# A change to a kernel

A Trainium2 kernel in Tile. Each change is traced through the code before it is run; then its result is given, and at the end why.

## The inputs

From the reference program:

~~~python
D_MODEL = 1024
BATCH = 1
SEQ = 2048
DEPTH = 1
CHUNK = 64
N_LEFT_CHUNKS = 8
A_HEADS = 8
A_HEAD_DIM = 64
A_WIDTH = A_HEADS * A_HEAD_DIM
REL_CLIP = 128
R_HEADS = 8
R_KEY_DIM = 64
R_VAL_DIM = 128
R_QK_WIDTH = R_HEADS * R_KEY_DIM
R_V_WIDTH = R_HEADS * R_VAL_DIM
ROPE_BASE = 10000.0
NORM_EPS = 1e-6
GN_EPS = 1e-5
NEG_INF = -1e30
IN_SPLITS = (A_WIDTH, A_WIDTH, A_WIDTH, A_WIDTH, R_QK_WIDTH, R_QK_WIDTH, R_V_WIDTH, R_V_WIDTH, D_MODEL, D_MODEL)
IN_WIDTH = 4 * A_WIDTH + 2 * R_QK_WIDTH + 2 * R_V_WIDTH + 2 * D_MODEL
kernel_name = "hybrid_chunk_attn_retention_gated"
_drawn_inputs = setup_inputs
def setup_inputs(seed: int = 0) -> dict:
    key = jax.random.key(seed)
    ks = jax.random.split(key, 10)
    x = jax.random.normal(ks[0], (BATCH, SEQ, D_MODEL), jnp.float32)
    norm_gain = 1.0 + 0.01 * jax.random.normal(ks[1], (DEPTH, D_MODEL), jnp.float32)
    w_in = jax.random.normal(ks[2], (DEPTH, D_MODEL, IN_WIDTH), jnp.float32) * D_MODEL ** -0.5
    rel_bias = 0.5 * jax.random.normal(ks[3], (DEPTH, A_HEADS, 2 * REL_CLIP + 1), jnp.float32)
    gn_gain = 1.0 + 0.01 * jax.random.normal(ks[4], (DEPTH, R_V_WIDTH), jnp.float32)
    w_out_attn = jax.random.normal(ks[5], (DEPTH, A_WIDTH, D_MODEL), jnp.float32) * A_WIDTH ** -0.5
    w_out_ret = jax.random.normal(ks[6], (DEPTH, R_V_WIDTH, D_MODEL), jnp.float32) * R_V_WIDTH ** -0.5
    w_out = jax.random.normal(ks[7], (DEPTH, D_MODEL, D_MODEL), jnp.float32) * D_MODEL ** -0.5
    final_gain = 1.0 + 0.01 * jax.random.normal(ks[8], (D_MODEL,), jnp.float32)
    return {"x": x, "norm_gain": norm_gain, "w_in": w_in, "rel_bias": rel_bias,
            "gn_gain": gn_gain, "w_out_attn": w_out_attn, "w_out_ret": w_out_ret,
            "w_out": w_out, "final_gain": final_gain}
def setup_inputs(seed=0):
    import zlib
    import numpy as np
    out = dict(_drawn_inputs(seed))
    spreads = {}
    factors = {'norm_gain': 7.951, 'rel_bias': 5.108, 'gn_gain': 8.0, 'final_gain': 5.996}
    for name, (base, spread) in spreads.items():
        noise = np.random.default_rng([zlib.crc32(name.encode()), seed]).standard_normal(out[name].shape)
        drawn = base * np.exp(spread * noise) if base else spread * noise
        out[name] = __import__('jax').numpy.asarray(drawn.astype(out[name].dtype))
    for name, factor in factors.items():
        out[name] = (out[name] * factor).astype(out[name].dtype)
    return out
~~~

## The kernel

This version passes the check below. Parts that the changes do not touch are left out, as marked.

~~~python
from collections import deque
from contextlib import ExitStack
import numpy as np
import concourse.bass as bass
import concourse.tile as tile
from concourse import mybir
from concourse._compat import with_exitstack
from concourse.masks import make_identity
F32 = mybir.dt.float32
F32R = mybir.dt.float32r
BF16 = mybir.dt.bfloat16
I32 = mybir.dt.int32
AF = mybir.ActivationFunctionType
ALU = mybir.AluOpType
AX = mybir.AxisListType
PSUM = bass.MemoryType.PSUM
DRAM = bass.MemoryType.DRAM
P = 128
SEQ = 2048
DM = 1024
CHUNK = 64
HEADS = 8
HD = 64
DV = 128
B = 512
NB = SEQ // B
T = 256
WIN = 640
ROPE_BASE = 10000.0
NORM_EPS = 1e-6
GN_EPS = 1e-5
MASK = 1e30
RSQRT_MAGIC = 1597463007.0
C_QA, C_KA, C_VA, C_GA = 0, 512, 1024, 1536
C_QR, C_KR, C_VR, C_GR = 2048, 2560, 3072, 4096
C_MA, C_MR = 5120, 6144
ORDERS = {"p": (0, 4, 1, 2, 3, 5, 6), "g": (0, 1, 3, 2, 4, 5, 6)}
ORDERS["h"] = (0, 5, 1, 2, 4, 3, 6)
ORDERS["f"] = LAST = (0, 3, 1, 2, 4, 5, 6)
ORDERS["s"], ORDERS["o"], ORDERS["l"] = (0, 4, 3, 1, 2, 5, 6), (0, 4, 1, 2, 3, 5, 6), (0, 4, 1, 2, 5, 6, 3)
AHEAD = 3
PARTS = 8
RAWS = 3
SUMS = 3
# ... lines 45 to 51 stand in the diff
ATT_FILLS = (1.0, 1.0)
PV_LAG = 3
RET_FILLS = (1.9, 2.2)
ROT_LATE = 10
PUT = 6
RAW_LEADS = (9, 8)
ROW_LEADS = (8, 7, 6, 5)
TR_LATER = 16
YR_0 = (2, 10, 1)
YR_1 = (102, 15, 2)
ONE = 31
@with_exitstack
def hybrid_kernel(
    ctx: ExitStack,
    tc: tile.TileContext,
    x: bass.AP,
    norm_gain: bass.AP,
    w_in: bass.AP,
    rel_rev: bass.AP,
    gn_gain: bass.AP,
    w_out_attn: bass.AP,
    w_out_ret: bass.AP,
    w_out: bass.AP,
    final_gain: bass.AP,
    rot_k: bass.AP,
    rot_q: bass.AP,
    dmask: bass.AP,
    kdecay: bass.AP,
    onehot: bass.AP,
    out: bass.AP,
):
    nc = tc.nc
    gammas = [1.0 - 2.0 ** (-5.0 - h) for h in range(HEADS)]
    const = ctx.enter_context(tc.tile_pool(name="const", bufs=1))
    res = ctx.enter_context(tc.tile_pool(name="res", bufs=1))
    wp = ctx.enter_context(tc.tile_pool(name="wp", bufs=1))
    small = ctx.enter_context(tc.tile_pool(name="small", bufs=4))
    ps_acc = ctx.enter_context(tc.tile_pool(name="ps_acc", bufs=4, space=PSUM))
    dram = ctx.enter_context(tc.tile_pool(name="dram", bufs=1, space=DRAM))
    phase = [None]
    epool, xpool = [None], [None]
    def r32(ap):
        return ap.bitcast(F32)
    def ACC(name):
        return ps_acc.tile([P, 512], F32, tag="acc", name=name)
    def C(name, dt=F32):
        return wp.tile([P, 512], dt, tag="c", bufs=CS, name=name)
    def E(name, dt=F32, shape=(P, 512)):
        return epool[0].tile(list(shape), dt, tag="e", name=name)
    def TR(name):
        return xpool[0].tile([P, 512], F32, tag="tr", name=name)
    def D(name, shape, dt=F32):
        return dram.tile(list(shape), dt, name=name)
    def open_phase(name, e_bufs, tr_bufs=0):
        st = ExitStack()
        phase[0] = st
        epool[0] = st.enter_context(tc.tile_pool(name=f"e_{name}", bufs=e_bufs, reuse_waits="tile"))
        if tr_bufs:
            xpool[0] = st.enter_context(
                tc.tile_pool(name=f"tr_{name}", bufs=tr_bufs, space=PSUM, reuse_waits="tile")
            )
        return st
    class Ordered:
        def __init__(self, engine):
            self.engine = engine
        def __getattr__(self, name):
            op = getattr(self.engine, name)
            def call(*a, **k):
                return tc.keep_in_program_order(op(*a, **k))
            return call
    strict = [True]
    class Sometimes(Ordered):
        def __getattr__(self, name):
            return super().__getattr__(name) if strict[0] else getattr(self.engine, name)
    pe, act, dve, pool = Ordered(nc.tensor), Sometimes(nc.scalar), Sometimes(nc.vector), Sometimes(nc.gpsimd)
    dma = Ordered(nc.sync).dma_start
    ident = const.tile([P, P], F32, name="ident")
    make_identity(nc, ident)
    gn = const.tile([P, HEADS], F32, name="gn")
    ng = const.tile([P, 8], F32, name="ng")
    NOH = 2 * ONE + 1
    ohr = const.tile([P, NOH], F32R, name="ohr")
    R = [
        [res.tile([P, 4, B], F32R, tag=f"r{m}{n}", name=f"r{m}{n}") for n in range(2)]
        for m in range(7)
    ]
    cscr = [D(f"cs_{m}", [4, P, B]) for m in range(7)]
    qascr = [[D(f"qas_{p}_{b}", [P, 2, 2, T], F32R) for b in range(NB)] for p in range(4)]
    kascr = [[D(f"kas_{h}_{b}", [P, B], F32R) for b in range(NB)] for h in range(HEADS)]
    vascr = [[D(f"vas_{h}_{b}", [P, B], F32R) for b in range(NB)] for h in range(HEADS)]
# ... lines 142 to 145 left out
    uascr = [[D(f"uas_{p}_{b}", [P, B]) for b in range(NB)] for p in range(4)]
    oascr = [[D(f"oas_{p}_{b}", [P, B]) for b in range(NB)] for p in range(4)]
    urscr = [[D(f"urs_{h}_{b}", [P, B]) for b in range(NB)] for h in range(HEADS)]
    orscr = [[D(f"ors_{p}_{b}", [2, P, B]) for b in range(NB)] for p in range(4)]
    yrscr = [D(f"yrs_{h}", [P, B]) for h in range(HEADS)]
    mascr = [[D(f"mas_{d}_{b}", [P, B]) for b in range(NB)] for d in range(8)]
    mrscr = [[D(f"mrs_{d}_{b}", [P, B]) for b in range(NB)] for d in range(8)]
    tascr = [[D(f"tas_{d}_{b}", [P, B]) for b in range(NB)] for d in range(8)]
    mxscr = [D(f"mxs_{b}", [8, P, B]) for b in range(NB)]
# ... lines 155 to 157 left out
    rsscr = [D(f"rss_{s}", [32, B]) for s in range(2)]
# ... lines 159 to 170 left out
        for _ in range(3):
# ... lines 172 to 189 left out
    def later(n, fn):
        order[0] += 1
        deferred.append((steps[0] + n, order[0], fn, free[0]))
        deferred.sort(key=lambda e: e[:2])
    def emit(at=0):
        _, _, fn, was = deferred.pop(at)
# ... lines 196 to 198 left out
    def put(lag, dst, src):
        later(lag, lambda: dma(dst, src))
    def soon(n, fn):
        later(n, fn) if ahead[0] else fn()
    def flush():
        while at := [n for n, e in enumerate(deferred) if not e[3]]:
            emit(at[0])
    class Chunk:
        def __init__(self, job, c):
            self.job, self.c = job, c
            self.raw, self.parts, self.b = None, {}, None
            self.ps, self.started, self.done, self.got = {}, set(), set(), {}
        def load(self, js=None):
            self.raw = self.raw or []
            for j in range(self.job.kh) if js is None else js:
                raw = wp.tile([P, 4, T], F32, tag="raw", bufs=RAWS, name=f"raw_{self.job.name}_{self.c}_{j}")
                (dma if self.job.resident else act.dma_start)(raw, self.job.stream(self.c, j))
                self.raw.append(raw)
        def half(self, j, c):
            if self.job.paired[self.c]:
                return self.raw[j].rearrange("p k (i h c) -> p k h i c", i=4, h=2)[:, :, c]
            return self.raw[j][:, :, c * P:(c + 1) * P]
        def shaped(self, t):
            return t.rearrange("p k (i c) -> p k i c", i=4) if self.job.paired[self.c] else t
        def make(self, key, src, eng):
            name = f"{self.job.name}_{self.c}_{key}"
# ... lines 225 to 228 left out
            self.parts[key] = ws
        def matmuls(self, o, ws, rs, start, stop):
            for k in range(4):
                mm = lambda a, b, first, last: pe.matmul(
                    o, a[:, k, :], b[:, k, :], start=first, stop=last, skip_group_check=True
# ... lines 234 to 245 left out
    SUM_AT = {
# ... lines 247 to 249 left out
        "first": {0: ("t1",), 3: ("t2",), 2: ("t3",), 5: ("t4",)},
# ... lines 251 to 257 left out
    class Strassen(Chunk):
# ... lines 259 to 261 left out
        def sum(self, dst, one, two, ring=None):
# ... lines 263 to 272 left out
        def before(self):
# ... lines 274 to 276 left out
            for k, q in enumerate(((1, 1), (1, 0), (0, 1), (0, 0)) if last else ((0, 0), (1, 1), (1, 0), (0, 1))):
                later(1 + 3 * k, lambda q=q: load(q))
        def sums(self, n):
            if self.b is None and len(self.raw or ()) == 2:
                self.b = {f"b{j + 1}{c + 1}": self.half(j, c) for j in range(2) for c in range(2)}
            for s in SUMS_OF:
                if s[0] in SUM_AT[self.job.orders[self.c] if strict[0] else "loose"].get(n, ()):
# ... lines 284 to 293 left out
        def product(self, n):
# ... lines 295 to 297 left out
            first = bank not in self.started
            self.started.add(bank)
            if self.c == len(job.chunks) - 1 and job.name == "out" and n == 3:
                yield from self.ending(o, self.parts.pop(n), R[m])
                return
            yield from self.matmuls(o, self.parts.pop(n), R[m], first, True)
# ... lines 304 to 332 left out
        def ending(self, o, ws, rs):
            os = o[:, 0:T], ACC("ps_out_end")[:, 0:T]
            for h in range(2):
                cs = slice(T * h, T * h + T)
                for k in range(4):
                    for n, (i, j) in enumerate(((0, 0), (0, 1), (1, 0))):
                        pe.matmul(
                            os[h], ws[i][:, k, :], rs[j][:, k, cs],
                            start=h == 1 and k + n == 0, stop=k == 3 and n == 2, skip_group_check=True,
# ... lines 342 to 356 left out
    class Rows(Strassen):
# ... lines 358 to 386 left out
        def prepare(self, at):
# ... lines 388 to 397 left out
            self.parts[at] = wh, wl
            *dsts, half = self.SUMS_AFTER.get(2 * ORDERS["g"].index(n) + kk, (0,))
            for dst in dsts:
                self.made(dst, half)
        def product(self, at):
            n, kk = at
            m, _, bank = PRODUCTS[n]
            wh, wl = self.parts.pop(at)
            for side in self.sides:
                o = side.bank(bank)
                first = bank not in side.started and kk == 0
                for k in range(2):
                    for t in range(2):
                        tok = slice((2 * side.a + t) * P, (2 * side.a + t + 1) * P)
                        rh, rl = (R[m][i][:, 2 * kk + k, tok] for i in range(2))
                        for q, (r, w) in enumerate(((rh, wh), (rh, wl), (rl, wh))):
                            pe.matmul(
                                o[:, t * T:(t + 1) * T], r, w[:, k, :],
                                start=first and k + t + q == 0, stop=kk == 1 and k + t + q == 4,
                                skip_group_check=True,
# ... lines 418 to 425 left out
    class Plain(Chunk):
        def at(self, n):
            kh = self.job.kh
            return n // (2 * kh), n // kh % 2, n % kh
        def prepare(self, n):
            c, i, j = self.at(n)
            if i == 0:
                self.make((c, j), self.half(j, c), dve)
        def product(self, n):
            job = self.job
            c, i, j = self.at(n)
            ws = self.parts[c, j] if i == 0 else self.parts.pop((c, j))
            o = self.bank((c, i))
            yield from self.matmuls(o, ws, R[job.resident[i, j]], j == 0, j == job.kh - 1)
            if j == job.kh - 1:
# ... lines 441 to 444 left out
    class Front(Chunk):
        def prepare(self, n):
# ... lines 447 to 450 left out
            ws = [R[m][part][:, slot, :].rearrange("p (k c) -> p k c", k=4) for part in range(2)]
# ... lines 452 to 454 left out
            self.parts[j, c] = ws
        def product(self, n):
            i, j, c = n
            o = self.bank((i, c))
            yield from self.matmuls(o, self.parts[j, c], R[((0, 1), (6, 2))[i][j]], j == 0, j == 1)
            if j:
                self.job.epilogue(self.c, i, c, o, True)
    class Job:
        def __init__(self, name, n, stream, epilogue, lo_pool=(), kh=2, resident=None, before=None, front=0, rows=()):
            self.name, self.kh, self.stream, self.epilogue = name, kh, stream, epilogue
            self.resident, self.lo_pool, self.before, self.front = resident, lo_pool, before, front
            self.paired = [False] * n
            self.when = 0 if not resident else 2 * (kh - 1)
            self.lead = 1 if not resident else kh
# ... lines 469 to 471 left out
            per = range(4 * kh) if resident else ORDERS[name[0]]
# ... lines 473 to 477 left out
            if name == "p1":
                self.orders[:2] = "first", "second"
# ... lines 480 to 505 left out
    def dense(jobs):
        chunks = [ch for job in jobs for ch in job.chunks]
        following = dict(zip(chunks, chunks[1:]))
        starts = [k for k, (job, ch, n) in enumerate(seq) if isinstance(ch, Plain) and ch.at(n)[2] == 0]
        count, begins = {}, {}
        for at, (job, ch, n) in enumerate(seq):
            if isinstance(ch, Strassen):
                begins.setdefault(ch, at)
        sooner = {at - lead: (ch, [j]) for ch, at in begins.items()
                  for j, lead in enumerate(ROW_LEADS if isinstance(ch, Rows) else RAW_LEADS)}
        one, two_, three = jobs[2].chunks[:3]
# ... lines 517 to 520 left out
        at = begins[one]
        sooner[at - 8], sooner[at - 5] = (one, [0]), (one, [1])
        first_out = jobs[-1].chunks[0]
        at = begins[first_out]
# ... lines 525 to 527 left out
        operands = {begins[ch] - 2: ch for ch in begins if ch.job.before}
        for at, (job, ch, n) in enumerate(seq):
            free[0] = job.name[0] == "g"
            count[ch] = count.get(ch, 0) + 1
# ... lines 532 to 546 left out
            for fn in hooks.get((job.name, ch.c, n), ()):
# ... lines 548 to 575 left out
    def start_up():
# ... lines 577 to 582 left out
        left, right = slice(0, P), slice(P, T)
# ... lines 584 to 586 left out
        def rows(xs, tok, t):
            for f in range(2):
                (act.dma_start if f and not tok else dma)(
                    xs[t][f], x[0, tok + t * P:tok + (t + 1) * P, 512 * f:512 * f + 512]
                )
        def quarter(c, key):
            j, h = int(key[1]) - 1, int(key[2]) - 1
            dma(ch[c].b[key], w_cols(w_in, jobs[0].cols[c], 2, j)[:, :, h * P:(h + 1) * P])
# ... lines 595 to 622 left out
        lower = epool[0].tile([P, 4, T], F32, tag="late", bufs=2, name="lower")
        ch[1].b.update({"b21": lower[:, :, left], "b22": lower[:, :, right]})
# ... lines 625 to 628 left out
        one = small.tile([P, 1], F32, tag="one", bufs=1, name="one")
# ... lines 630 to 634 left out
        rows(xb, B, 0)
        rows(xb, B, 1)
        for c in range(2):
            quarter(c, "b21")
            quarter(c, "b22")
            rows(xb, B, 2 + c)
# ... lines 641 to 739 left out
    def second_half(at):
        ss = small.tile([P, 8, 2], F32, tag="ss8", bufs=1, name="ss8")
        rs = small.tile([P, 8], F32, tag="rs8", bufs=1, name="rs8")
        def norm(t):
            xs = [E(f"xn_{t}_{f}") for f in range(2)]
            for f in range(2):
                dma(xs[f], x[0, 2 * B + t * P:2 * B + (t + 1) * P, 512 * f:512 * f + 512])
# ... lines 747 to 758 left out
        def piece(k):
            tiles = {}
            def fetch(i, f):
                a = tiles[i, f] = E(f"xs_{k}_{i}_{f}", shape=(P, 4, P))
                rows = x[0, (2 + i) * B:(3 + i) * B, 512 * f + k * P:512 * f + (k + 1) * P]
                dma(a, rows.rearrange("(t p) c -> p t c", p=P))
# ... lines 765 to 779 left out
            def first():
# ... lines 781 to 802 left out
            later(26, first)
# ... lines 804 to 807 left out
    def refill(m, k, src, lag):
        wh, wl = R[m][0][:, k, :], R[m][1][:, k, :]
        dma(r32(wl), src)
# ... lines 811 to 813 left out
        m, at = PRODUCTS[n][0], LAST.index(n)
# ... lines 815 to 826 left out
    def two(name, shape=(P, 512)):
# ... lines 828 to 839 left out
    def ep_ka(cc, b, j, src, ps):
        p = 2 * cc + j
        def go():
            kh, kl = two(f"ka_{b}_{p}")
            act.copy(kh, src)
            def rest():
                dve.tensor_tensor(kl, src, r32(kh), ALU.subtract)
                for i in range(2):
                    put(PUT, r32(kascr[2 * p + i][b][0:64, :]), r32(kh[64 * i:64 * i + 64, :]))
                    put(PUT, r32(kascr[2 * p + i][b][64:128, :]), r32(kl[64 * i:64 * i + 64, :]))
# ... lines 850 to 857 left out
    def ep_va(cc, b, j, src, ps, a):
        parts = src.rearrange("p (t q u d) -> p q u t d", t=2, q=2, u=2)
        vt = []
        def high(q):
            vt.append(E(f"vat_{b}_{a}_{j}_{q}", F32R, (P, 2, 2, P)))
            act.copy(vt[q][:, :, :, 0:HD], parts[:, q])
        def low(q):
            dve.tensor_tensor(vt[q][:, :, :, HD:P], parts[:, q], r32(vt[q][:, :, :, 0:HD]), ALU.subtract)
# ... lines 866 to 872 left out
    def load_tables(kind, cc, b):
        two_ = (rot_k[cc], kdecay[cc]) if kind == "k" else (rot_q[0, cc], rot_q[1, cc])
        tables[kind, cc, b] = [E(f"cs_{kind}_{cc}_{b}_{n}") for n in range(2)]
        for t, src in zip(tables[kind, cc, b], two_):
            dma(t, src[:, b * B:(b + 1) * B])
    firsts = {}
    def ep_rotated(kind):
        def epilogue(cc, b, j, src, ps):
# ... lines 881 to 884 left out
            j0, a0 = firsts.pop((kind, cc, b))
            xs = [a, a0] if j0 else [a0, a]
# ... lines 887 to 893 left out
            def both(n):
                dve.tensor_tensor(xs[n], xs[n], ts[n], ALU.add if n else ALU.subtract)
            late = 0 if b % 2 else ROT_LATE
            for n in range(2):
                later(late + 1 + n, lambda n=n: cross(n))
                later(late + 3 + 2 * n, lambda n=n: own(n))
                later(late + 4 + 2 * n, lambda n=n: both(n))
# ... lines 901 to 976 left out
    def projection(name, s, kinds, lo_pool=(), front=0):
        rows = [c for c, (col, _, _) in enumerate(kinds) if col in (C_VA, C_VR)]
        cols = [col + (2 * T if c in rows else T) * cc for c, (col, _, cc) in enumerate(kinds)]
        def epilogue(c, i, j, src, ps, *a):
            kinds[c][1](kinds[c][2], 2 * s + i, j, src, ps, *a)
        for c, (col, _, cc) in enumerate(kinds):
# ... lines 983 to 988 left out
        job.paired = [col in (C_KR, C_QR) for col, _, _ in kinds]
# ... lines 990 to 1003 left out
    def finish_yr(h, b, m, lead, hold=0):
        a, u, r = (E(f"{n}_{h}_{b}") for n in ("yr", "yv", "rb"))
        dma(a, orscr[h // 2][b][h % 2])
        dma(u, urscr[h][b])
        dma(r, rsscr[b // 2][8 * b + h].rearrange("(o d) -> o d", o=1).broadcast_to([P, B]))
# ... lines 1009 to 1016 left out
        at = max(lead + 5, hold - steps[0])
# ... lines 1018 to 1022 left out
    def before_ba(s):
        def load(c, i, j):
            d, b = 2 * c + j, 2 * s + i
            g = C(f"ga_{d}_{b}")
            dma(g, mascr[d][b])
# ... lines 1028 to 1034 left out
    def before_br(s):
        def load(c, i, j):
            d, b = 2 * c + j, 2 * s + i
            g, ta = C(f"gr_{d}_{b}"), C(f"ta_{d}_{b}")
            dma(g, mrscr[d][b])
            dma(ta, tascr[d][b])
# ... lines 1041 to 1050 left out
    def fill_wo(k):
        a = {}
        for i, j in ((0, 0), (1, 0), (1, 1), (0, 1)):
            a[i, j] = E(f"wo_{i}_{j}_{k}")
            row = (4 * j + k) * P
            dma(a[i, j], w_out[0, row:row + P, 512 * i:512 * i + 512])
# ... lines 1057 to 1064 left out
            dve.tensor_tensor(s2, s3, a[1, 1], ALU.add)
        def rest():
            dve.tensor_tensor(s4, a[0, 1], s2, ALU.subtract)
            place(1, a[0, 1])
            dve.tensor_tensor(a[1, 0], a[1, 0], a[1, 1], ALU.add)
            place(3, a[1, 0])
        later(10, sums)
        later(13, rest)
    def place_wo(m, first, every):
        for k in range(4):
            def low(k=k):
                dve.tensor_tensor(R[m][1][:, k, :], wo[m, k], r32(R[m][0][:, k, :]), ALU.subtract)
            later(first + every * k, lambda k=k: act.copy(R[m][0][:, k, :], wo[m, k]))
            later(first + every * k + 2, low)
    def mx_stream(c, j):
        b, u = c // 2, c % 2
        return mxscr[b][4 * j:4 * j + 4, :, T * u:T * u + T].rearrange("k p t -> p k t")
    rows_out, tiny = {}, []
    def before_out(c, i, j):
        t = 2 * c + j
        xr, fg = E(f"xr_{t}_{i}"), E(f"fg_{t}_{i}")
        dma(xr, x[0, t * P:(t + 1) * P, 512 * i:512 * i + 512])
        dma(
            fg, final_gain[512 * i:512 * i + 512].rearrange("(o d) -> o d", o=1).broadcast_to([P, 512]),
        )
        return xr, fg
    def ep_out(c, i, j, src, ps, half=None):
        t = 2 * c + j
        got = jobs[-1].chunks[c].got
        xr, fg = whole = got[i, j]
        if half is not None:
            xr, fg = (a[:, T * half:T * half + T] for a in whole)
        if c not in rows_out:
            rows_out[c] = ({}, small.tile([P, 2, 3], F32, tag="fs", bufs=3, name=f"fs_{c}"))
        tiles, fs = rows_out[c]
        last = c == SEQ // T - 1
        def added():
            dve.scalar_tensor_tensor(xr, src, 0.25, xr, ALU.mult, ALU.add)
            later(1, squares)
        def squares():
            junk = E(f"jk_{t}_{i}_{half or 0}", BF16)[:, 0:xr.shape[-1]]
            at = 2 if half == 0 else i
            act.activation(junk, xr, AF.Square, scale=DM ** -0.5, accum_out=fs[:, j, at:at + 1])
            pool.tensor_tensor(fg, xr, fg, ALU.mult)
            if half == 0:
                later(1, lambda: dve.tensor_tensor(fs[:, j, 1:2], fs[:, j, 1:2], fs[:, j, 2:3], ALU.add))
                return
            tiles[j, i] = whole[1]
            if len(tiles) == 4:
                finish()
        def finish():
            if not tiny:
                tiny.append(TR("tiny"))
            y = tiny[0][:, 0:2]
            r, tmp, v = (small.tile([P, 2], F32, tag=f"f{n}", bufs=2, name=f"f{n}_{c}") for n in "rtv")
            def first():
                dve.scalar_tensor_tensor(v, fs[:, :, 0], NORM_EPS, fs[:, :, 1], ALU.add, ALU.add)
                act.activation(tmp, v, AF.Sqrt)
            def scaled(j, f):
                a, w = tiles[j, f], r[:, j:j + 1]
                if last and not j:
                    dve.tensor_scalar(a, a, w, None, ALU.mult)
                elif last and f:
                    pool.tensor_scalar(a, a, w, 1.0, ALU.mult, ALU.mult)
                else:
                    act.mul(a, a, w)
                dst = out[0, (2 * c + j) * P:(2 * c + j + 1) * P, 512 * f:512 * f + 512]
                if last:
                    (act.dma_start if j else dma)(dst, a)
                else:
                    put(4, dst, a)
            later(3, first)
            later(5, lambda: refine(v, y, tmp, r))
            for k in range(4):
                later(7 + k, lambda k=k: scaled(k // 2, k % 2))
        added() if ps else later(1, added)
    def attention(s, sbp, ps_wide):
        ATT_FILL = ATT_FILLS[s]
        wide = ps_wide.tile([P, 1536], F32, tag="wide", name="wide")
        po = ps_wide.tile([P, 512], F32, tag="po", name="po")
# ... lines 1145 to 1154 stand in the diff
        def load_vs(h, b):
            if s and b == 2:
                load_v(h, 1)
            load_v(h, b)
        def load_q(h, b, un):
            q = E(f"qa_{h}_{b}_{un}", F32R, (P, 2, T))
            rows = qascr[h // 2][b][64 * (h % 2):64 * (h % 2) + 64, un]
            for half in range(2):
# ... lines 1163 to 1169 stand in the diff
            bt = sbp.tile([P, WIN], F32, tag="bt", bufs=2, name=f"bt_{h}")
            if s:
                near = bt[:, 384:640]
                dma(near, bandscr[h])
            else:
                near = E(f"near_{h}")[:, 0:256]
                dma(near, bass.AP(tensor=row.tensor, offset=row.offset, ap=[[1, P], [1, 256]]))
            bts[h] = bt, near
        def turn_bias(h):
            bt, near = bts[h]
            bts[h] = bt
            edge = near[:, 0:1] if s else near[:, 255:256]
            def far():
                for n in range(3):
                    act.copy(bt[:, P * n:P * n + P], edge.broadcast_to([P, P]))
            def close():
                if not s:
                    act.copy(bt[:, 384:640], near[:, ::-1])
                    pool.memset(bt[0:64, WIN - 64:WIN], MASK)
                    put(4, bandscr[h], bt[:, 384:640])
                pool.memset(bt[64:128, 0:64], MASK)
            later(1, close)
            later(0, far)
        def soft(h, b, t):
            un, a = divmod(t, 2)
            nm = f"{h}_{b}_{t}"
            if b > 0:
                s0, c0 = ((P, 384), (WIN + P, 256))[a]
                parts = [(0, c0), (c0, WIN)]
                w, k0 = WIN, t * P
            else:
                s0 = 1024 * a
                w, k0 = (t + 1) * P, B
                parts = [(0, w)]
# ... lines 1204 to 1215 stand in the diff
            def least():
                pair, at = (t, 0) if b > 0 else ((0, 0), (1, 0), (1, 2 * P), (0, P))[t]
                if (h, b, pair) not in wholes:
                    wholes[h, b, pair] = sbp.tile([P, WIN], F32, tag="pr", bufs=PR_BUFS, name=f"pr_{nm}")
                prs[h, b, t] = wholes[h, b, pair][:, at:at + w]
                dve.tensor_tensor_reduce(
                    prs[h, b, t], sp, bt[:, WIN - w:WIN], 1.0, 3.0e38, ALU.add, ALU.min, mn,
                )
            def exps():
                pr = prs[h, b, t]
                act.activation(pr[:, 0:w], pr[:, 0:w], AF.Exp, bias=mn, scale=-1.0, accum_out=rsum)
            def normed():
                pr = prs[h, b, t]
                dve.reciprocal(rsum, rsum)
                pool.tensor_scalar(pr[:, 0:w], pr[:, 0:w], rsum, 1.0, ALU.mult, ALU.mult)
            later(1, least)
            later(2, exps)
            later(4, normed)
        def weighted(h, b, gr):
            k0 = 0 if b > 0 else 4
            js = ((0, 1), (2,), (3,), (4,), (5,), (7, 6))[gr]
            tp = ACC(f"tp_{h}_{b}_{gr}")
            c, cut, parts = 0, [], []
            for j in js:
                ts = range(max(0, j - 4), min(4, j + 1))
                cut.append((j, c, ts))
                for t in ts:
                    at = (j - max(t, k0)) * P
                    pe.transpose(tp[:, c:c + P], prs[h, b, t][:, at:at + P], ident)
                    c += P
            def part(which):
                p = E(f"pt{which}_{h}_{b}_{gr}", F32R)
                parts.append(p)
                if which == "h":
                    act.copy(p[:, 0:c], tp[:, 0:c])
                else:
                    dve.tensor_tensor(p[:, 0:c], tp[:, 0:c], r32(parts[0][:, 0:c]), ALU.subtract)
            def product():
                for j, at, ts in cut:
                    n = len(ts) * P
                    v4 = vts[h, b - 1 + j // 4][:, j % 4, :]
                    for i, p in enumerate(parts):
                        pe.matmul(
                            po[:, ts[0] * P:ts[0] * P + n], v4, p[:, at:at + n],
                            start=j == (0 if b > 0 else 4) and i == 0, stop=gr == 5 and j == 6 and i == 1,
                            skip_group_check=True,
                        )
                if gr == 5:
                    later(1, out_)
            def out_():
                oa, u = E(f"oa_{h}_{b}")[0:64], uts[h, b]
                act.copy(oa, po[64:128])
                later(1, lambda: dve.tensor_tensor(oa, po[0:64], oa, ALU.add))
                later(3, lambda: pool.tensor_tensor(oa, oa, u, ALU.mult))
                put(6, oascr[h // 2][b][64 * (h % 2):64 * (h % 2) + 64], oa)
            part("h")
            later(1, lambda: part("l"))
            later(PV_LAG + (gr == 0), product)
        def plan(b):
            if b == 0:
                return 9, {2: 3, 4: 4, 6: 5}, {1: 0, 3: 1, 5: 2, 7: 3}
            return 12, {0: 0, 2: 1, 4: 2, 6: 3, 8: 4, 10: 5},                 {2: 0, 6: 1, 8: 2, 10: 3} if s else {2: 0, 4: 3, 6: 1, 8: 2}
        def slot(m, n, groups, softs):
            after = units[m + 1] if m + 1 < len(units) else None
            if n == 0 and after:
                h, b = after
                load_q(h, b, 1)
                if b == 2 * s and h + 1 < HEADS:
                    load_bias(h + 1)
                if b == 2 * s + 1 and h + 1 < HEADS:
                    turn_bias(h + 1)
# ... lines 1287 to 1300 stand in the diff
        fill(2)
        for m in range(-1, len(units)):
            length, *plans = plan(units[m][1] if m >= 0 else 2 * s + 1)
            for n in range(length):
                slot(m, n, *plans)
                if n == length - 2 and m + 2 < len(units):
# ... lines 1307 to 1312 stand in the diff
        RET_FILL = RET_FILLS[s]
        ssq = ps_ret.tile([32, 512], F32, tag="ssq", bufs=1, name="ssq")
        state = epool[0].tile([HD, 2, DV], F32, tag="state", bufs=1, name="state")
        sstks = {}
        todo = [(p, st) for p in range(4) for st in range(4 * s, 4 * s + 4)]
        tiles, values, dms = {}, {}, {}
        begun = [False]
        def load_scored(p, st):
            b, un = st // 2, st % 2
            nm = f"{p}_{st}"
            cc = p // 2
            ks = E(f"kr_{nm}", F32R, (P, 2, T))
            qs = []
            for n in range(2):
                dma(
                    r32(ks[64 * n:64 * n + 64]),
                    r32(krscr[cc][b][un, n, 2 * (p % 2):2 * (p % 2) + 2]).rearrange("i c h t -> (c h) i t"),
                )
            for i in range(2):
                q = E(f"qr_{nm}_{i}", F32R, (P, 2, T))
                for half in range(2):
                    dma(
                        r32(q[64 * half:64 * half + 64]),
                        r32(qrscr[cc][b][un, 2 * (p % 2) + i]).rearrange("c h n t -> (c h) n t"),
                    )
                qs.append(q)
            tiles[p, st] = ks, qs
        def load_valued(p, st):
            b, un = st // 2, st % 2
            nm = f"{p}_{st}"
            kd = E(f"kd_{nm}", F32R, (P, 2, T))
            dma(r32(kd), r32(kdscr[p][b][:, un]))
            vs = []
            for t in range(2):
                v = E(f"vr_{nm}_{t}", F32R, (P, 2, 2, DV))
                dma(r32(v), r32(vrscr[p][b][:, 2 * un + t]))
                vs.append(v)
            values[p, st] = vs, kd.rearrange("p i (t c) -> p i t c", t=2)
        def load_state(p, st):
            if st == 4:
                dma(state.rearrange("p i c -> p (i c)"), stscr[p])
                sstk = epool[0].tile([P, 2, DV], F32R, tag="sstk", bufs=2, name=f"sstk_{p}_{st}")
                dma(r32(sstk).rearrange("p i c -> p (i c)"), r32(skscr[p]))
                sstks[p, 4] = sstk
        def load_mask(p, i):
            dms.setdefault(p, []).append(E(f"dm_{p}_{i}")[:, 0:T + P])
            dma(dms[p][i], dmask[2 * p + i])
        def scores(p, st, i):
            nm = f"{p}_{st}_{i}"
            ks, qs = tiles[p, st]
            sp = ps_ret.tile([P, 512], F32, tag="sr", bufs=2, name=f"sr_{nm}")[:, 0:T + P]
            for kk in range(2):
                o = sp[:, kk * T:T + kk * P]
                kcol = ks[:, i, kk * P:(kk + 1) * P]
                pe.matmul(o, kcol, qs[i][:, 0, kk * P:], start=True, stop=False)
                pe.matmul(o, kcol, qs[i][:, 1, kk * P:], start=False, stop=True)
            got = []
            def masked():
                sm = E(f"sm_{nm}")[:, 0:T + P]
                dve.tensor_tensor(sm, sp, dms[p][i], ALU.mult)
                later(2, lambda: high(sm))
            def high(sm):
                got.append(E(f"sh_{nm}", F32R)[:, 0:T + P])
                act.copy(got[0], sm)
                later(2, lambda: low(sm))
            def low(sm):
                got.append(E(f"sl_{nm}", F32R)[:, 0:T + P])
                pool.tensor_tensor(got[1], sm, r32(got[0]), ALU.subtract)
            later(1, masked)
            return got
        def update(p, st):
            vs, kd = values[p, st]
            kv = ACC(f"kv_{p}_{st}")
            for i in range(2):
                for kk in range(2):
                    pe.matmul(
                        kv[:, i * 256:(i + 1) * 256], kd[:, i, kk, :], vs[kk][:, :, i, :],
                        start=(kk == 0), stop=(kk == 1),
                    )
            kvv = kv.rearrange("p (i c) -> p i c", i=2)
# ... lines 1393 to 1419 left out
        def output(p, st, i, parts, ops):
            qs, vs = tiles[p, st][1], values[p, st][0]
            o = ops[:, i * T:(i + 1) * T]
            sure(lambda: len(parts) == 2 and (st == 0 or (p, st) in sstks))
            sh, sl = parts
# ... lines 1425 to 1428 left out
            for kk in range(2):
                vh, vl = (vs[kk][:, n, i, :] for n in range(2))
                c = slice(kk * T, T + kk * P)
                ok = o[:, kk * P:]
                for n, (v, t) in enumerate(((vh, sh), (vh, sl), (vl, sh))):
                    pe.matmul(ok, v, t[:, c], start=(st == 0 and kk == 0 and n == 0), stop=(n == 2),
                              skip_group_check=bool(kk))
        def evacuate(p, st, ops):
# ... lines 1437 to 1458 left out
            def sums():
                sure(lambda: len(got) == 2)
                for i in range(2):
                    r = 8 * b + 2 * p + i
                    for n, t in enumerate(got):
                        pe.matmul(
                            ssq[:, un * T:(un + 1) * T], ohr[:, ONE - r:ONE - r + 32],
                            t[:, i * T:(i + 1) * T],
                            start=not begun[0], stop=(p == 3 and st == 4 * s + 3 and i == 1 and n == 1),
                            skip_group_check=True,
                        )
                        begun[0] = True
# ... lines 1471 to 1480 left out
        parts = {items[0]: scores(*items[0])}
        fill(RET_FILL)
        parts[items[1]] = scores(*items[1])
        fill(RET_FILL * 2)
        for n, (p, st, i) in enumerate(items):
# ... lines 1486 to 1496 left out
            output(p, st, i, parts.pop((p, st, i)), ops)
            if i == 1:
                pend = evacuate(p, st, ops)
            if n + 2 < len(items):
                parts[items[n + 2]] = scores(*items[n + 2])
# ... lines 1502 to 1514 left out
        for _ in range(3):
# ... lines 1516 to 1520 left out
        chain.append(lambda: dma(rsscr[s], y))
        for n, fn in enumerate(chain):
# ... lines 1523 to 1531 left out
    RYA = [{(0, 0): 0, (1, 0): 4}, {(0, 0): 5, (1, 0): 2}]
    RYR = [{(0, 0): 6, (0, 1): 1, (1, 0): 3, (1, 1): 0}, {(0, 0): 4, (0, 1): 5, (1, 0): 2, (1, 1): 6}]
    for s in range(2):
        jobs.append(Job(f"ba{s}", 4, w_stream(w_out_attn, [T * c for c in range(4)], 1), ep_ba(s),
                        kh=1, resident=RYA[s], before=before_ba(s)))
# ... lines 1537 to 1540 left out
    end, at = {}, 0
# ... lines 1542 to 1561 left out
    at = end["g0"] // 4
# ... lines 1563 to 1568 left out
    def tables_():
        oh = E("oh", shape=(P, NOH))
        ext = E("ext", shape=(HEADS, 257))
        row = E("row", shape=(HEADS, 511))
        dma(oh, onehot[:, 0:NOH])
        dma(ext, rel_rev)
        dma(gn, gn_gain.rearrange("o (k p) -> p (o k)", p=P))
# ... lines 1576 to 1584 left out
    def heads(s):
        st = open_phase(f"att{s}", E_ATT)
        with tc.tile_pool(name=f"sbp{s}", bufs=1, reuse_waits="tile") as sbp:
            with tc.tile_pool(name=f"ps_wide{s}", bufs=1, space=PSUM, reuse_waits="tile") as ps_wide:
                attention(s, sbp, ps_wide)
# ... lines 1590 to 1592 left out
        with tc.tile_pool(name=f"ps_ret{s}", bufs=1, space=PSUM, reuse_waits="tile") as ps_ret:
# ... lines 1594 to 1607 left out
    for key in ("b11", "b12", "b21", "b22"):
        ch.b[key] = E(f"{key}_p1", shape=(P, 4, P))
        j, h = int(key[1]) - 1, int(key[2]) - 1
        dma(ch.b[key], w_cols(w_in, jobs[2].cols[1], 2, j)[:, :, h * P:(h + 1) * P])
# ... lines 1612 to 1623 left out
    for s, (first, every, of) in enumerate((YR_0, YR_1)):
        for n, (i, h) in enumerate((i, h) for i in range(1 - s, 2) for h in range(HEADS)):
            hold = free_at + h % 4 if s and i and h > 3 else 0
            later(
                first + every * n // of,
# ... lines 1629 to 1633 left out
def _constants():
    half = HD // 2
    inv = np.power(np.float32(ROPE_BASE), -np.arange(half, dtype=np.float32) / np.float32(half))
# ... lines 1637 to 1643 left out
    gq, gk = (np.repeat(g.reshape(2, 4, 1, SEQ), half, axis=2).reshape(2, P, SEQ) for g in (gq, gk))
# ... lines 1645 to 1680 left out
~~~

## The check

Each version is built for the chip and then run in the instruction-level simulator with its race detector on. The run must end, and the outputs must be finite and agree with the reference within bounds. A version can fail by a data race, a semaphore race, a deadlock, NaN or inf, wrong values, a read of memory that it has not written, or a refusal by the build. The simulator fills memory that was never written with NaN and refuses most reads of bytes that still belong to an earlier tile. Tile gives a tile its slot at its first write; tiles of one tag take their slots in the order in which the code first writes them, while other ready work may be reordered; a deadlock over slots is found when the kernel is built. The race detector takes semaphore waits and drains, with what follows from them, as order. Queue order serves between TensorE's matmuls and transposes, except in the row-tile case below; on another engine it does not order a compute instruction's write after an earlier compute instruction's read, whatever the distance. It also counts as data races, when nothing orders them, two engines on one PSUM bank and 32-partition quadrant, reads included; two matmuls from different row tiles of one tiling mode into one bank and quadrant; and two Pool instructions in which different Q7 cores both read or both write the same 16 partitions, the cores being counted from each operand's start partition. A wait on an engine's compute instruction covers its earlier compute instructions. Most reads of SBUF or PSUM bytes last written under another tensor's name are refused, padding included.

## Change 1, to the kernel above

~~~diff
--- before.py
+++ after.py
@@ -45,7 +45,7 @@
 LO_LAG = 4
 CS = 6
 E_PROJ = 19
-E_ATT = 11
+E_ATT = 10
 E_RET = 22
 E_MRG = 23
 PR_BUFS = 5
@@ -1145,10 +1145,16 @@
         kts, vts, qts, bts, uts, oas, prs = {}, {}, {}, {}, {}, {}, {}
         units = [(h, b) for h in range(HEADS) for b in (2 * s, 2 * s + 1)]
         wholes = {}
+        both = sbp.tile([P, B], F32, tag="both", name="both")
         def load_k(h, b):
             kts[h, b] = sbp.tile([P, 2 * B], F32R, tag="kt", bufs=2, name=f"ka_{h}_{b}")
             for n in range(1 if b == 0 else 0, 2):
                 dma(r32(kts[h, b][:, n * B:n * B + B]), r32(kascr[h][b - 1 + n]))
+            if b == 1:
+                load_again(h, b)
+        def load_again(h, b):
+            dma(both[64:128, 0:P], r32(kascr[h][b - 1][0:64, 3 * P:]))
+            dma(both[64:128, P:], r32(kascr[h][b][0:64, 0:3 * P]))
         def load_v(h, b):
             vts[h, b] = E(f"va_{h}_{b}", F32R, (P, 4, P))
             dma(r32(vts[h, b]).rearrange("p t c -> p (t c)"), r32(vascr[h][b]))
@@ -1163,7 +1169,7 @@
                 dma(r32(q[64 * half:64 * half + 64]), r32(rows))
             qts[h, b, un] = q
         def load_u(h, b):
-            uts[h, b] = E(f"ua_{h}_{b}")[0:64]
+            uts[h, b] = both[0:64]
             dma(uts[h, b], uascr[h // 2][b][64 * (h % 2):64 * (h % 2) + 64])
         def load_bias(h):
             row = escr[h]
@@ -1204,12 +1210,18 @@
             sp = wide[:, s0:s0 + w]
             k = kts[h, b]
             q = qts[h, b, un]
-            for part in range(2):
+            qc = slice(a * P, (a + 1) * P)
+            def half(n, j0, j1):
+                kh = (both.bitcast(F32R)[64:128, k0 + j0 - 3 * P:k0 + j1 - 3 * P] if n else k[0:64, k0 + j0:k0 + j1])
+                pe.matmul(sp[:, j0:j1], q[64 * n:64 * n + 64, 1, qc], kh, start=False, stop=True)
+            for j0, j1 in parts:
+                pe.matmul(sp[:, j0:j1], q[:, 0, qc], k[:, k0 + j0:k0 + j1], start=True, stop=False)
+            if b > 0 and (t or not s):
+                for n, (j0, j1) in sorted(enumerate(parts if t < 3 else parts[::-1]), key=lambda x: x[1][1] - x[1][0]):
+                    half(n, j0, j1)
+            else:
                 for j0, j1 in parts:
-                    pe.matmul(
-                        sp[:, j0:j1], q[:, part, a * P:(a + 1) * P], k[:, k0 + j0:k0 + j1],
-                        start=(part == 0), stop=(part == 1),
-                    )
+                    half(0, j0, j1)
             mn = small.tile([P, 1], F32, tag="mn", name=f"mn_{nm}")
             rsum = small.tile([P, 1], F32, tag="rsum", name=f"rsum_{nm}")
             bt = bts[h]
@@ -1287,14 +1299,16 @@
             if n == 6:
                 if m + 2 < len(units):
                     load_k(*units[m + 2])
-                if m >= 0:
-                    load_u(*units[m])
+            if n == 7 and m >= 0:
+                load_u(*units[m])
             if n in groups and m >= 0:
                 weighted(*units[m], groups[n])
             if n in softs and after:
                 soft(*after, softs[n])
         load_bias(0)
         load_k(*units[0])
+        if s:
+            load_again(*units[0])
         load_q(*units[0], 0)
         fill(12)
         turn_bias(0)
@@ -1307,6 +1321,8 @@
                     load_q(*units[m + 2], 0)
                 if n == length - 1 and m + 1 < len(units):
                     load_vs(*units[m + 1])
+                    if s and m + 2 < len(units):
+                        load_again(*units[m + 2])
                 fill(ATT_FILL if m >= 0 or n > 1 else 0)
         fill(PV_LAG + 3)
     def retention(s, ps_ret):
~~~

### Trace

1. The diff in order.
   - `E_ATT` 11 to 10: tag "e" of the attention phases has one slot fewer.
   - New tile `both` [128, 512] F32 in `sbp`. `load_again` writes its partitions 64-127 from the high rows of `kascr`; `load_k` calls it when `b == 1`.
   - `load_u`: u moves from an "e" tile to `both[0:64]`.
   - `soft`: the q-low product contracts 64 rows, from k[0:64] (row tile 0) or `both[64:128]` (row tile 64), into `wide`.
   - `slot`: `load_u` moves from n == 6 to n == 7.
   - For s = 1, `load_again` runs before the loop and at n == length-1.

2. Space. An "e" tile here is at most 2048 bytes per partition (`qa` (P,2,T), `va` (P,4,P)). `both` is 512 x 4 = 2048 bytes. One slot goes and one tile comes, so the sum is level.

3. Does a ring of 10 deadlock? Slots come from a free pool, so peak liveness matters.
   - The old `ua` was written at n=6 and read by the pool multiply in the next unit. With gr 5 at n=10, `product` lands after 3 fills (slots 10, 11, 0), `out_` in the fill of slot 1 and the multiply in the fill of slot 4, one step per fill at `ATT_FILL` 1.0.
   - So `ua` held a slot except in roughly slots 5 and 6; only there is the ring really smaller.
   - For b=1 at n=5 the live tiles are two `va`, two `qa`, about four `pt` and one `oa`: nine. At n=2-3 the same kinds are live, and formerly `ua` lay on top. At n=1 `near` may still be held.
   - For s=1 the extra `va` arrive at n=length-1, when `ua` also was live. The window is no new peak among printed tiles. "e" tiles of the dense work inside `fill` are in left-out lines.

4. Values: is the new product the same sum? `load_q` writes the same 64 rows into both halves of q. Before, part 1 gave ql·(kh+kl). Now it gives ql·kh, since `ep_ka` puts kh in rows 0-63 of `kascr`. The lost ql·kl is a product of two residues and negligible. Part 0 still contracts all 128 rows.

5. Column range. k columns 0-511 are block b-1, 512-1023 block b. `both` columns 0-127 take b-1 columns 384-511, and 128-511 take b columns 0-383, so `both` stands for k columns 384-895.
   - t=0: n=1 has (384,640), k0=0: both 0-255.
   - t=1: (256,640), k0=128: 0-383.
   - t=2: (384,640), k0=256: 256-511.
   - t=3, reversed: n=1 has (0,256), k0=384: 0-255.
   All indices are inside, and each column is the right key.

6. Banks of `wide`. a=0 starts at 128: part (0,384) is bank 0, part (384,640) bank 1. a=1 starts at 768: (0,256) is bank 1, (256,640) bank 2. Within one `soft` the two row tiles thus write different banks. The Trainium skill's PSUM page warns that different row tiles must not touch one bank at the same time, so the question is across calls.
   - t=0 leaves row tile 64 in bank 1; t=1 puts row tile 0 there. t=1 leaves row tile 64 in bank 2; t=3 puts row tile 0 there.
   - Between calls stands `later(1, least)`, emitted in the fill after the slot; softs are at least two slots apart. `least` reads all of `sp` and so waits on the last half-product, which covers earlier ones on TensorE. The next call's full-height matmul into that bank must wait for that DVE read, as Tile serialises same-bank pairs of two engines within a tensor. So row tile 64 → DVE → full matmul → row tile 0 is ordered by waits.
   - For b=0, and t=0 with s=1, only `half(0, ...)` runs; it follows an earlier `least` too.

7. Full-height matmul followed by a half in the same bank: these are different tiling modes, and queue order serves. Start flags: each part has its own bank, `start=True` on the full product clears that bank's bits, and the half adds. Clearing bank 1 for a=0 leaves the other columns' data intact, and their group has already ended.

8. Is `both[64:128]` written before its first read, and not too early?
   - s=0: `load_k(*units[m+2])` at n == 6 with units[m+2] at b=1. At m=-1 this loads units[1]; its softs run in trip m=0. At m=1 (b=1), softs in that trip are for b=0, which skip `both`; unit 1's reads were in trip 0. Reads and overwrites alternate correctly.
   - s=1: the first load stands before the loop. In trip m, softs of units[m+1] are at n=2, 6, 8, 10; `load_again(*units[m+2])` at n=11 follows t=3. At m=len-2 the guard `m + 2 < len(units)` stops it. The reads of one unit are all traced before the next load, so the WAR becomes a wait.

9. Is u overwritten before the earlier unit's multiply is traced? From step 3 the multiply of m-1 appears in the fill of slot 4 (from gr 5 at n=10). For a b=0 unit of length 9, gr 5 at n=6 gives `product` after slot 8, `out_` after slot 0 and the multiply after slot 3. `load_u` at n == 7 comes later, and n=7 exists in a length-9 trip. Its own reader follows in the next trip. After the last unit `fill(PV_LAG + 3)` gives 6 fills on top of slots 10 and 11: eight, of seven needed.

10. Operands. `pool.tensor_tensor(oa, oa, u, ...)` has both inputs at partition 0 in SBUF. q[64:128] and `both[64:128]` both start at 64, a legal row position; output is 128 partitions. DMA source and destination are both F32 views. `both.bitcast(F32R)` feeds bytes that the writer already rounded to F32R; the passing `r32` stores into F32R tiles are likewise F32-view writes. Whether the builder objects to an F32-named tile read as F32R is not stated by the Trainium skill, and nothing printed refuses it.

11. Do the sync-queue waits close a cycle? `load_u` waits on a pool multiply traced earlier; `load_again` waits on matmuls traced earlier. `both` has no slot rotation, so neither waits on later code.

12. Weighing. No fault was found. The riskiest new access is the row-tile-0 matmul into bank 1 or 2 after row tile 64; `least`, reading `sp` between calls, closes it. The unseen "e" users and the F32R view leave some doubt. The forecast is a pass.

Verdict before the run: it passes the check (chance of passing: 77 in 100).

### Result

The version passed the check. It also gave the right result on a Trainium2 chip.

## Why change 1 passed

A near version failed with a data race:

~~~text
PsumBankConflict: PSUM bank conflict (core 0): PE WRITE(wide_4214) and the earlier PE WRITE(wide_4214) both use PSUM bank 5, partitions 0-31, and nothing orders them: the earlier instruction is PE instruction #2009 and engine PE is only synchronized with PE instructions through #1993. PSUM collision: two Tensor Engine matmuls from different row tiles (stationary operands at SBUF partitions 0 and 64, tiling mode 64x128) write the same PSUM bank quadrant (partitions 0-127 and 0-127) without ordering. The PE array runs different row tiles of one tiling mode concurrently; on trn2 this is NRT error 1004 (PSUM_COLLISION) at 4 or more fp32 columns per matmul and silently wrong sums at 1-2 columns.
[cut]
~~~

From that version to this one (the hunks that bear on the fault; one other is left out):

~~~diff
--- before.py
+++ after.py
@@ -1211,23 +1212,15 @@
             q = qts[h, b, un]
             qc = slice(a * P, (a + 1) * P)
-            def half(n, j0, j1, **k):
-                kh = (both.bitcast(F32R)[64:128, k0 + j0 - B:k0 + j1 - B] if n else kts[h, b][0:64, k0 + j0:k0 + j1])
-                pe.matmul(sp[:, j0:j1], q[64 * n:64 * n + 64, 1, qc], kh, skip_group_check=True, **k)
-            paired = b > 0 and (t or not s)
-            first = {0: (384, 512), 1: (256, 384)}.get(t) if paired else None
-            if first:
-                half(0, *first, start=True, stop=False)
+            def half(n, j0, j1):
+                kh = (both.bitcast(F32R)[64:128, k0 + j0 - 3 * P:k0 + j1 - 3 * P] if n else k[0:64, k0 + j0:k0 + j1])
+                pe.matmul(sp[:, j0:j1], q[64 * n:64 * n + 64, 1, qc], kh, start=False, stop=True)
             for j0, j1 in parts:
-                begun = first and j0 <= first[0] < j1
-                pe.matmul(sp[:, j0:j1], q[:, 0, qc], k[:, k0 + j0:k0 + j1], start=not begun, stop=False,
-                          skip_group_check=True)
-            if paired:
-                lower, upper = (((0, 384), (512, 640)), ((0, 256), (384, 640)), ((0, 384), (384, 640)),
-                                ((0, 256), (256, 640)))[t]
-                for n, at in ((0, lower), (1, upper)) if t == 3 else ((1, upper), (0, lower)):
-                    half(n, *at, start=False, stop=True)
+                pe.matmul(sp[:, j0:j1], q[:, 0, qc], k[:, k0 + j0:k0 + j1], start=True, stop=False)
+            if b > 0 and (t or not s):
+                for n, (j0, j1) in sorted(enumerate(parts if t < 3 else parts[::-1]), key=lambda x: x[1][1] - x[1][0]):
+                    half(n, j0, j1)
             else:
                 for j0, j1 in parts:
-                    half(0, j0, j1, start=False, stop=True)
+                    half(0, j0, j1)
             mn = small.tile([P, 1], F32, tag="mn", name=f"mn_{nm}")
             rsum = small.tile([P, 1], F32, tag="rsum", name=f"rsum_{nm}")
~~~

The riskiest place is `soft`: two 64-row products on row tiles 0 and 64, both writing `wide`. The near version's message supplies the rule, and the PSUM page agrees: matmuls from different row tiles of one tiling mode must not write one bank and quadrant unordered.

Here each part gets exactly one half-product. `half(n, j0, j1)` runs over `parts`, whose inner cut is a bank edge: with `s0` = 128, columns 384-639 of `sp` are 512-767 of `wide`; with 768, `(256, 640)` starts at 1024. So no bank receives both row tiles in one call. Between calls `least` reads all of `sp`, and the next full-height write into that bank must wait for it.

The near version split a part. For t = 0, `half(0, *first, start=True, stop=False)` wrote `sp` 384-511 from row tile 0, and `(512, 640)` later came from row tile 64, both in the middle bank of `wide`. For t = 1, 256-383 and 384-639 shared its last bank. The race detector did not count the full-height matmul between them as order: PE was "only synchronized with PE instructions through #1993", while the earlier write is #2009. The message does not name the call; bank 5 is likely the middle bank, hence t = 0. Removing `first` and shifting `both` to key columns 384-895 lets row tile 64 take whole parts.

The trace in hindsight. The forecast was right. Step 6 decided it: one row tile per bank inside a call, and `least` between calls. Step 3 is false: for b=1 at n=5 it counts "two `va`, two `qa`, about four `pt` and one `oa`: nine" and says "At n=1 `near` may still be held". For s = 0, `load_bias(h + 1)` at n = 0 writes `near`, and `turn_bias` reads it only in the next trip. So `near` lives through the whole b = 1 trip; its own list gives ten, the full ring. The other numbers recount correctly. Steps 3, 6 and 9 place deferred work by left-out `fill` lines. The run settles the ring of 10 and the F32R view of `both`, and the chip run gave the right result.

To carry over. When matmuls are split into 64-row tiles, list for every PSUM bank and quadrant which row tiles of one tiling mode write it; a second row tile needs a wait that covers the first one's write, or an explicit drain, between (here the wait for `least`), since in the near version the race detector did not count a full-height matmul between them as order.
